# Two-layer modulated trunk: convolution, attention, dense feed-forward, then mixture of experts

A Trainium2 kernel in raw Bass, and a series of changes to it. Each change is traced through the code, then its result is given.

The tensor, scalar and vector engines walk the same list `steps`, and each issues its own part of a step; the engines meet only through counting semaphores. `sp` streams weight granules into a ring of 7 slots. For each granule that is split, the scalar engine writes a float32r copy to `w_hi`, the vector engine writes the remainder to `w_lo`, and the tensor engine forms three products from the parts. `take` hands out PSUM banks in rotation and, before a bank is reused, waits for the semaphore value stored in `holder`. After the steps, these engines and `sp` loop over expert items, each with 42 granules in the same ring.

## The inputs

The reference program's inputs, by name, type and shape:

~~~text
x: float32 [1, 256, 1024]
c: float32 [1, 1024]
w_ada: float32 [2, 1024, 6144]
b_ada: float32 [2, 6144]
w_in: float32 [2, 1024, 4608]
conv_dw_w: float32 [2, 31, 512]
conv_dw_b: float32 [2, 512]
conv_ln_g: float32 [2, 512]
conv_ln_b: float32 [2, 512]
w_conv_out: float32 [2, 512, 1024]
w_attn_out: float32 [2, 1024, 1024]
attn_sinks: float32 [2, 16]
w_o: float32 [2, 1024, 1024]
post_ln_g: float32 [2, 2, 1024]
post_ln_b: float32 [2, 2, 1024]
ffn_w1: float32 [1, 1024, 2816]
ffn_w3: float32 [1, 1024, 2816]
ffn_w2: float32 [1, 2816, 1024]
moe_router: float32 [1, 1024, 8]
moe_w1: float32 [1, 8, 1024, 3584]
moe_w3: float32 [1, 8, 1024, 3584]
moe_w2: float32 [1, 8, 3584, 1024]
~~~

## The kernel

This version passes the check below. Parts that the changes do not touch are left out, as marked.

~~~python
from contextlib import ExitStack
import concourse.bass as bass
from concourse import mybir
F32 = mybir.dt.float32
F32R = mybir.dt.float32r
I32 = mybir.dt.int32
ALU = mybir.AluOpType
ACT = mybir.ActivationFunctionType
AX = mybir.AxisListType
P = 128
D = 1024
KB = D // P
S = 256
TB = S // P
DEPTH = 2
HEADS, KV_HEADS, HD = 16, 4, 64
GRP = HEADS // KV_HEADS
CHUNK = 64
CONV = 512
CB = CONV // P
TAPS = 31
PAD = TAPS - 1
DFF = 2816
FT = 256
NFT = DFF // FT
E = 8
DFFE = 3584
ET = 512
NET = DFFE // ET
ALPHA = (2.0 * DEPTH) ** 0.25
EPS = 1e-5
FAR = -1e38
SLOTS = 7
GRAIN = 2048
AHEAD = 3
ITEM_GRAINS = 6 * NET
TAPS_STEP = 9
MAX_ITEMS = E + 3
C_BADA, C_LNG, C_LNB, C_C, C_CG, C_CB, C_DWB, C_DW = 0, 96, 128, 160, 168, 176, 184, 256
def mixing_steps(l):
    ada = [(0, i) for i in range(4, 10)] if l == 0 else [(1, 6), (1, 7)]
    main = [("u", l, 0), ("u", l, 1), ("kv", l, 0), ("q", l, 0), ("scores", l, 0), ("q", l, 1),
            ("normalise", l, 0), ("scores", l, 1), ("probsT", l, 0), ("gate", l, 0), ("normalise", l, 1), ("pv", l, 0),
            ("scores", l, 2), ("probsT", l, 1), ("gate", l, 1), ("normalise", l, 2), ("pv", l, 1),
            ("scores", l, 3), ("probsT", l, 2), ("gate", l, 2), ("normalise", l, 3), ("pv", l, 2),
            ("probsT", l, 3), ("gate", l, 3), ("pv", l, 3), ("convT", l, 0), ("attn_out", l, 0),
            ("normT", l, 0), ("gains", 2 * l, 0), ("conv_out", l, 0), ("attn_out", l, 1),
            ("w_o", l, 0), ("w_o", l, 1)]
    out = []
    for n, step in enumerate(main):
        fill = ada and step[0] in ("u", "kv", "q", "gate") and (n >= 2 or l == 0)
        if fill:
            al, ai = ada.pop(0)
            out += [("ada", al, ai), step, ("ada_cols", al, ai)]
        else:
            out.append(step)
    assert not ada
    return out
# ... lines 59 to 77 left out
SPLIT_STEPS = ("u", "q", "kv", "gate", "conv_out", "attn_out", "w_o", "ffn_up", "ffn_down")
def granules(steps):
    load = []
    for kind, l, i in steps:
        if kind == "ada" or kind in SPLIT_STEPS:
            load += [(kind, l, i, g) for g in range(1 if kind == "ffn_down" else 2)]
    return load
def up_at(f):
    return 0 if f == 0 else 6 * f - 2
def down_at(f):
    return 6 * f + 8 if f < NET - 1 else ITEM_GRAINS - 2
def trunk(nc, x, c, w_ada, b_ada, w_in, conv_dw_w, conv_dw_b, conv_ln_g, conv_ln_b, w_conv_out,
# ... lines 90 to 97 left out
    def landed(n):
        return n % SLOTS, 16 * (n // SLOTS + 1)
    with ExitStack() as ctx:
        def sb(name, shape, dt=F32):
            return ctx.enter_context(nc.sbuf_tensor(name, shape, dt))
        def sem(name):
            return ctx.enter_context(nc.semaphore(name))
# ... lines 105 to 142 left out
        ps = ctx.enter_context(nc.psum_tensor("ps", [P, 8, 512], F32))
# ... lines 144 to 212 left out
        ada_used = sem("ada_used")
        ada_cols_done = sem("ada_cols_done")
        mod_part_ready = sem("mod_part_ready")
        mod_raw_ready = sem("mod_raw_ready")
        scales_ready = sem("scales_ready")
        turn_done = sem("turn_done")
        hT_act = sem("hT_act")
        hT_dve = sem("hT_dve")
        in_hi_ready = sem("in_hi_ready")
        in_lo_ready = sem("in_lo_ready")
        o_hi_ready = sem("o_hi_ready")
        zT_hi_ready = sem("zT_hi_ready")
        zT_lo_ready = sem("zT_lo_ready")
        mg_hi_ready = sem("mg_hi_ready")
# ... lines 227 to 306 left out
        def rows_of(kind):
            return {"ffn_up": KB, "ffn_down": 2, "conv_out": 2}.get(kind, 4)
        def cut_in(v, k):
            return v.rearrange("p (k n) -> p k n", k=k)
# ... lines 311 to 313 left out
        def used(step):
            kind, l, i = step
            return split_no[(kind, l, i, 0 if kind == "ffn_down" else 1)] + 1
        def merged_at(kb):
            return (kb + CB) % KB
# ... lines 319 to 321 left out
        def _(pe):
            holder = [None] * 8
            turn, size = [0], [8]
            def take(key, freed_by, banks=None):
                if banks is None:
                    b = turn[0] % size[0]
                    turn[0] += 1
                else:
                    b = banks
                if holder[b] is not None:
                    pe.wait_ge(*holder[b])
                holder[b] = freed_by
                bank_of[key] = b
                return b
            def split(g):
                k = split_no[g]
                pe.wait_ge(lo_ready, k + 1)
                n = rows_of(g[0])
                return cut_in(w_hi[:, k % AHEAD, :], n), cut_in(w_lo[:, k % AHEAD, :], n)
            def product(to, stat, stat_at, mov, mov_at, start, stop):
                (sh, sl), (mh, ml) = stat, mov
                nc.tensor.matmul(to, sh[stat_at], mh[mov_at], start=start, stop=False, skip_group_check=True)
                nc.tensor.matmul(to, sh[stat_at], ml[mov_at], start=False, stop=False, skip_group_check=True)
                return nc.tensor.matmul(to, sl[stat_at], mh[mov_at], start=False, stop=stop, skip_group_check=True)
            whole = slice(None)
            layer_in, inner = (in_hi, in_lo), (mid_hi, mid_lo)
            def block(n, k=P):
                return slice(k * n, k * n + k)
# ... lines 350 to 356 left out
            pe.wait_ge(consts, 4)
            def ada(l, i):
                b = take(("ada", l, i), (mod_part_ready, 12 * l + i + 1))
                for r in range(2):
# ... lines 361 to 363 left out
                    for j in range(4):
                        mm = nc.tensor.matmul(ps[32 * j:32 * j + 32, b, :], c_wide[:, 4 * r + j, :], w[:, j, :],
                                              start=(r == 0), stop=(r == 1), tile_position=(0, 32 * j))
                    mm.then_inc(ada_used, 1)
            def ada_cols(l, i):
                n = 12 * l + i
# ... lines 370 to 375 left out
            def turn_stream(s, _):
                src = x_tok if s == 0 else xn
                if s == 0:
                    pe.wait_ge(x_in, 16)
                else:
                    pe.wait_ge(xn_ready, 2 * s)
                for j in range(4):
                    b = take(("turn", s, j), (hT_dve if j % 2 else hT_act, 4 * s + 2 * (j // 2) + 2))
                    for kb in (2 * j, 2 * j + 1):
                        for t in range(TB):
                            mm = nc.tensor.transpose(
                                ps[:, b, S * (kb % 2) + P * t:S * (kb % 2) + P * t + P],
                                src[:, t, P * kb:P * kb + P], ident[:, :])
                    mm.then_inc(turn_done, 1)
            def input_ready(l, kind, kb):
                if kind == "u":
                    pe.wait_ge(in_lo_ready, 8 * l + kb // 2 + 1)
                if kind == "attn_out":
                    pe.wait_ge(oT_ready, 4 * l + kb // 2 + 1)
# ... lines 395 to 419 left out
                                    start=first, stop=last)
                            mm = product(ps[:, bv, block(j, S)], layer_in, (whole, 4 * g + k, block(j)),
                                         w, (whole, k, slice(256, 512)), start=first, stop=last)
                    mm.then_inc(wts_used, 1)
            def scores(l, g):
                if g == 0:
                    pe.wait_ge(kv_ready, 5 * (l + 1))
                if g % 2 == 0:
                    pe.wait_ge(q_ready, 4 * l + g + 2)
                for i in range(GRP):
                    h = GRP * g + i
                    half = HD * (h % 2)
                    b = take(("scores", l, g, i), (biased, 16 * l + h + 1))
                    for t in range(TB):
                        mm = nc.tensor.matmul(ps[:, b, S * t:S * t + S],
                                              qT[half:half + HD, h // 2, P * t:P * t + P],
                                              kT[half:half + HD, g, :], start=True, stop=True)
                    mm.then_inc(scores_done, 1)
            def probs_turn(l, g):
                pe.wait_ge(probs_ready, 8 * (4 * l + g + 1))
                for i in range(GRP):
                    b = take(("probsT", l, g, i), (pT_ready, 16 * l + GRP * g + i + 1))
                    for n, (t, kb) in enumerate(((0, 0), (1, 0), (1, 1))):
                        mm = nc.tensor.transpose(ps[:, b, P * n:P * n + P],
                                                 probs_of[g % 2][:, 2 * i + t, P * kb:P * kb + P], ident[:, :])
                    mm.then_inc(probsT_done, 1)
            def pv(l, g):
                pe.wait_ge(pT_ready, 16 * l + GRP * (g + 1))
                b = take(("pv", l, g), (oT_ready, 4 * l + g + 1))
# ... lines 449 to 454 left out
                mm.then_inc(pv_done, 1)
            def conv_turn(l, _):
                pe.wait_ge(conv_step, CB * TAPS * (l + 1))
                for t in range(TB):
# ... lines 459 to 486 left out
            def attn_out(l, i):
                project("attn_out", lambda l, i, h: (gated_attn, 4 * l + 2 * i + h + 1), inner)(l, i)
# ... lines 489 to 501 left out
            def spread_gains(s, _):
                pe.wait_ge(diag_ready, s + 1)
                for h in range(2):
                    b = take(("gains", s, h), (gains_ready, 2 * s + h + 1))
                    mm = nc.tensor.matmul(ps[:, b, :], ones[:, :], lnbuf[:, 512 * h:512 * h + 512],
                                          start=True, stop=True)
                mm.then_inc(gains_done, 1)
# ... lines 509 to 535 left out
            def router(l, _):
                pe.wait_ge(router_split, 2)
                pe.wait_ge(in_lo_ready, 16)
                b = take(("router", 0), (mask_ready, 1))
                for t in range(TB):
# ... lines 541 to 557 left out
                  "gate": project("gate", lambda l, i, h: (gate_ready, 8 * l + 2 * i + h + 1)),
                  "kv": kv, "scores": scores, "probsT": probs_turn, "pv": pv, "convT": conv_turn,
                  "normT": norm_turn, "conv_out": conv_out, "attn_out": attn_out, "w_o": out_proj,
                  "gains": spread_gains, "ffn_up": ffn_up, "ffn_down": ffn_down, "router": router,
                  "ranks": ranks}
            for kind, l, i in steps:
                if kind == "normalise":
                    continue
                if kind == "ffn_up" and i == 0:
                    turn[0], size[0] = 0, 4
                if kind == "turn":
                    turn[0], size[0] = 0, 8
                do[kind](l, i)
            for b in range(8):
                if holder[b] is not None:
                    pe.wait_ge(*holder[b])
            def gather(n):
                pe.wait_ge(put_ready, 2 * n)
                for h in range(2):
                    for j in range(4):
                        kb = 4 * h + j
                        for t in range(TB):
                            mm = nc.tensor.matmul(ps[:, 5 + h, P * j:P * j + P], xn[:, t, P * kb:P * kb + P],
                                                  put[:, t, :], start=(t == 0), stop=(t == TB - 1))
                mm.then_inc(gather_done, 1)
            gather(1)
            pe.sem_inc(putT_done, 1)
            pe.sem_inc(scatter_done, 1)
            n_items = pe.value_load(items_i[0:1, 0:1], min_val=E, max_val=MAX_ITEMS)
            with pe.Fori(0, n_items) as it:
                def item_split(j, k):
                    pe.wait_ge(lo_ready, it * ITEM_GRAINS + (K0 + j + 1))
                    n = (K0 + j) % AHEAD
                    return cut_in(w_hi[:, n, :], k), cut_in(w_lo[:, n, :], k)
                def up(f):
                    for h in range(2):
                        for g in range(2):
                            w = item_split(up_at(f) + 2 * h + g, 4)
                            for k in range(4):
                                mm = product(ps[:, h, :], (hTi_hi, hTi_lo), (whole, 4 * g + k), w, (whole, k),
                                             start=(g == 0 and k == 0), stop=(g == 1 and k == 3))
                            mm.then_inc(wts_used, 1)
                def turn_hidden(f):
                    pe.wait_ge(hid_ready, it * NET + (NFT + f + 1))
                    for j in range(4):
                        mm = nc.tensor.transpose(ps[:, 2, block(j)], hid[:, block(j)], ident[:, :])
                    mm.then_inc(hidT_done, 1)
                def down(f):
                    pe.wait_ge(hid_lo_ready, it * NET + (NFT + f + 1))
                    if f == 0:
                        pe.wait_ge(y_item_ready, it * 2 + 1)
                    for g in range(2):
                        w = item_split(down_at(f) + g, 2)
                        for h in range(2):
                            for k in range(2):
                                mm = product(ps[:, 3 + h, :], (hidT_hi, hidT_lo), (whole, block(2 * g + k)),
                                             w, (whole, k, block(h, 512)),
                                             start=(f == 0 and g == 0 and k == 0),
                                             stop=(f == NET - 1 and g == 1 and k == 1))
                        mm.then_inc(wts_used, 1)
                pe.wait_ge(hTi_lo_ready, it + 1)
                for f in range(NET):
                    up(f)
                    if f == 0:
                        pe.wait_ge(y_added, it * 4 + 1)
                        pe.wait_ge(put_g_ready, it * 2 + 2)
                        for t in range(TB):
                            mm = nc.tensor.transpose(ps[:, 7, block(t)], put_g[:, t, :], ident[:, :])
                        mm.then_inc(putT_done, 1)
                    else:
                        down(f - 1)
                    turn_hidden(f)
                gather(it + 2)
                down(NET - 1)
                pe.wait_ge(putT_ready, it + 1)
                for n, (h, t) in enumerate(((0, 0), (0, 1), (1, 0), (1, 1))):
# ... lines 634 to 643 left out
        def _(act):
# ... lines 645 to 649 left out
            for j, r in enumerate((128, 64, 124, 124)):
                nc.scalar.copy(cols[:, P * j:P * j + r], ps[:, b, P * j:P * j + r]).then_inc(cols_ready, 1)
            act.wait_ge(cols_ready, 4)
            nc.scalar.activation(c_act[:, :], cols[:, C_C:C_C + KB], ACT.Silu).then_inc(c_ready, 1)
            def weights_done(step):
                act.wait_ge(wts_used, used(step))
            split_order = [g for g in load if g[0] != "ada"]
            def high(k):
                slot, value = landed(R0 + k - K0 if k >= K0 else ring_no[split_order[k]])
                act.wait_ge(slot_in[slot], value)
                if k >= AHEAD:
                    act.wait_ge(wts_used, k - AHEAD + 1)
                nc.scalar.copy(w_hi[:, k % AHEAD, :], ring[:, slot, :]).then_inc(hi_ready, 1)
            def ada(l, i):
                n = 12 * l + i
                act.wait_ge(ada_used, 2 * (n + 1))
                if n:
                    act.wait_ge(ada_cols_done, n)
                nc.scalar.copy(mod_part[:, :], ps[:, bank_of[("ada", l, i)], :]).then_inc(mod_part_ready, 1)
            def ada_cols(l, i):
                act.wait_ge(ada_cols_done, 12 * l + i + 1)
                nc.scalar.copy(mod_raw[:, l, 4 * i:4 * i + 4], ps[:, bank_of[("ada_cols", l, i)], 0:4])\
                    .then_inc(mod_raw_ready, 1)
            def turn_stream(s, _):
                act.wait_ge(scales_ready, s + 1)
                for j in range(4):
                    if j % 2 == 0:
                        act.wait_ge(turn_done, 4 * s + j + 1)
                        for kb in (2 * j, 2 * j + 1):
                            nc.scalar.activation(hT[:, kb, :], ps[:, bank_of[("turn", s, j)], S * (kb % 2):S * (kb % 2) + S],
                                                 ACT.Identity, bias=shift_c[:, s, kb:kb + 1],
                                                 scale=scale_c[:, s, kb:kb + 1]).then_inc(hT_act, 1)
                        act.wait_ge(hT_act, 4 * s + j + 2)
                    else:
                        act.wait_ge(hT_dve, 4 * s + j + 1)
                    nc.scalar.copy(in_hi[:, 2 * j:2 * j + 2, :], hT[:, 2 * j:2 * j + 2, :]).then_inc(in_hi_ready, 1)
            def u(l, i):
                if i == 1:
                    weights_done(("u", l, 1))
                    for h in range(2):
                        nc.scalar.activation(conv[:, 2 * h:2 * h + 2, :].rearrange("p a b -> p (a b)"),
                                             ps[:, bank_of[("u", l, 1, h)], :], ACT.Sigmoid).then_inc(sg_ready, 1)
            def q(l, i):
                weights_done(("q", l, i))
                for h in range(2):
                    kb = 4 * i + 2 * h
                    nc.scalar.mul(qT[:, kb:kb + 2, :].rearrange("p a b -> p (a b)"),
                                  ps[:, bank_of[("q", l, i, h)], :], HD ** -0.5).then_inc(q_ready, 1)
            def kv(l, _):
                weights_done(("kv", l, 0))
# ... lines 700 to 704 left out
                nc.scalar.copy(v_tok.rearrange("p a b -> p (a b)"), ps[:, bank_of[("kv", l, 1)], :])\
                    .then_inc(kv_ready, 1)
            def gate(l, i):
                weights_done(("gate", l, i))
                for h in range(2):
                    kb = 4 * i + 2 * h
                    nc.scalar.activation(gT[:, kb:kb + 2, :].rearrange("p a b -> p (a b)"),
                                         ps[:, bank_of[("gate", l, i, h)], :], ACT.Sigmoid).then_inc(gate_ready, 1)
            def scores(l, g):
                n = 4 * l + g
                pr = probs_of[g % 2]
                act.wait_ge(max_ready, n + 1)
                nc.scalar.activation(st_esink[:, g % 2, :], st_dsink[:, g % 2, :], ACT.Exp).then_inc(exp_ready, 1)
                for j in range(8):
                    nc.scalar.activation(pr[:, j, :], pr[:, j, :], ACT.Exp, bias=st_neg[:, g % 2, j:j + 1],
                                         accum_out=st_den[:, g % 2, j:j + 1]).then_inc(exp_ready, 1)
            def normalise(l, g):
                pr = probs_of[g % 2]
                act.wait_ge(rden_ready, 4 * l + g + 1)
                for j in range(8):
                    nc.scalar.mul(pr[:, j, :], pr[:, j, :], st_rden[:, g % 2, j:j + 1]).then_inc(probs_ready, 1)
            def probs_turn(l, g):
                n = 4 * l + g
                for i in range(GRP):
                    act.wait_ge(probsT_done, 4 * n + i + 1)
                    if i == 0 and n:
                        act.wait_ge(pv_done, n)
                    nc.scalar.copy(pT[:, i, :], ps[:, bank_of[("probsT", l, g, i)], 0:3 * P]).then_inc(pT_ready, 1)
            def pv(l, g):
                act.wait_ge(pv_done, 4 * l + g + 1)
                nc.scalar.copy(mid_hi[:, 2 * g:2 * g + 2, :].rearrange("p a b -> p (a b)"),
                               ps[:, bank_of[("pv", l, g)], :]).then_inc(o_hi_ready, 1)
            def conv_turn(l, _):
                for t in range(TB):
                    act.wait_ge(cvar_ready, 2 * l + t + 1)
                    nc.scalar.activation(sd[:, t:t + 1], mv[:, t, 1:2], ACT.Sqrt, bias=epsc[:, 0:1]).then_inc(csd_ready, 1)
            def norm_turn(l, _):
                for j in range(2):
                    act.wait_ge(normT_done, 2 * l + j + 1)
                    for cb in (2 * j, 2 * j + 1):
                        nc.scalar.activation(zT[:, cb, :], ps[:, bank_of[("normT", l, j)], S * (cb % 2):S * (cb % 2) + S],
                                             ACT.Silu, bias=cols[:, C_CB + CB * l + cb:C_CB + CB * l + cb + 1],
                                             scale=cols[:, C_CG + CB * l + cb:C_CG + CB * l + cb + 1]).then_inc(zT_ready, 1)
                    act.wait_ge(zT_ready, 4 * l + 2 * j + 2)
                    nc.scalar.copy(in_hi[:, 2 * j:2 * j + 2, :], zT[:, 2 * j:2 * j + 2, :]).then_inc(zT_hi_ready, 1)
            def merged_high(l, js):
                for j in js:
                    act.wait_ge(merged, 4 * l + j + 1)
                    to = merged_at(2 * j)
                    nc.scalar.copy(in_hi[:, to:to + 2, :], gT[:, 2 * j:2 * j + 2, :]).then_inc(mg_hi_ready, 1)
            def conv_out(l, _):
                merged_high(l, (0, 1))
            def attn_out(l, i):
                if i == 1:
                    merged_high(l, (2, 3))
            def spread_gains(s, _):
                act.wait_ge(gains_done, s + 1)
                if s:
                    act.wait_ge(y_gained, 4 * s)
                for h in range(2):
                    nc.scalar.copy(gains[:, 512 * h:512 * h + 512], ps[:, bank_of[("gains", s, h)], :])\
                        .then_inc(gains_ready, 1)
            def residual(s):
                for t in range(TB):
                    act.wait_ge(var_ready, 2 * s + t + 1)
                    nc.scalar.activation(sd[:, t:t + 1], mv[:, t, 1:2], ACT.Sqrt, bias=epsc[:, 0:1]).then_inc(sd_ready, 1)
            def out_proj(l, i):
                if i == 1:
                    residual(2 * l)
            def ffn_up(l, f):
# ... lines 775 to 777 left out
                nc.scalar.activation(gated_d[:, f % 2, :], ps[:, bank_of[("ffn_up", f, 0)], :], ACT.Silu)\
                    .then_inc(silu_ready, 1)
                act.wait_ge(hid_ready, f + 1)
                if f >= 2:
# ... lines 782 to 784 left out
            def ffn_down(l, f):
                if f == NFT - 1:
                    residual(1)
            def router(l, _):
                act.wait_ge(gap_ready, 1)
                nc.scalar.activation(route[:, 11, 0:2], route[:, 9, 0:2], ACT.Exp).then_inc(gap_exp, 1)
            do = {"ada": ada, "ada_cols": ada_cols, "turn": turn_stream, "u": u, "q": q, "kv": kv,
                  "gate": gate, "scores": scores, "normalise": normalise, "probsT": probs_turn, "pv": pv, "convT": conv_turn,
                  "normT": norm_turn, "conv_out": conv_out, "attn_out": attn_out, "gains": spread_gains, "w_o": out_proj,
                  "ffn_up": ffn_up, "ffn_down": ffn_down, "router": router}
            for kind, l, i in steps:
                if kind == "turn" and l == 0:
                    for k in range(AHEAD):
                        high(k)
# ... lines 799 to 807 left out
            def gathered():
                for j in range(4):
                    nc.scalar.activation(hTi[:, j, :], ps[:, 5, P * j:P * j + P], ACT.Identity,
                                         bias=shift_c[:, 3, j:j + 1], scale=scale_c[:, 3, j:j + 1]).then_inc(hTi_ready, 1)
            act.sem_inc(y_item_ready, 1)
            act.wait_ge(gather_done, 1)
            gathered()
            act.wait_ge(hTi_ready, 8)
            nc.scalar.copy(hTi_hi, hTi).then_inc(hTi_hi_ready, 1)
            n_items = act.value_load(items_i[0:1, 0:1], min_val=E, max_val=MAX_ITEMS)
            with act.Fori(0, n_items) as it:
                def item_high(j):
                    slot, value = landed(R0 + j)
                    act.wait_ge(slot_in[slot], it * (16 * ITEM_GRAINS // SLOTS) + value)
                    act.wait_ge(wts_used, it * ITEM_GRAINS + (K0 + j - AHEAD + 1))
                    nc.scalar.copy(w_hi[:, (K0 + j) % AHEAD, :], ring[:, slot, :]).then_inc(hi_ready, 1)
                for f in range(NET):
                    for g in range(3):
                        item_high(up_at(f) + g + AHEAD)
                    act.wait_ge(wts_used, it * ITEM_GRAINS + (K0 + up_at(f) + 4))
                    act.wait_ge(hid_ready, it * NET + (NFT + f))
                    nc.scalar.activation(gated, ps[:, 0, :], ACT.Silu).then_inc(silu_ready, 1)
                    item_high(up_at(f) + 3 + AHEAD)
# ... lines 831 to 841 left out
                act.wait_ge(hTi_ready, it * 8 + 16)
                nc.scalar.copy(hTi_hi, hTi).then_inc(hTi_hi_ready, 1)
                item_high(down_at(NET - 1) + AHEAD)
                act.wait_ge(wts_used, it * ITEM_GRAINS + (K0 + ITEM_GRAINS))
                for h in range(2):
                    nc.scalar.copy(y_item[:, 512 * h:512 * h + 512], ps[:, 3 + h, :]).then_inc(y_item_ready, 1)
                item_high(down_at(NET - 1) + 1 + AHEAD)
            residual(3)
        @block.vector
        def _(dve):
            count = [0]
            def link(ins):
                count[0] += 1
                ins.then_inc(dve_chain, 1)
                dve.wait_ge(dve_chain, count[0])
# ... lines 857 to 867 left out
            def weights_done(step):
                dve.wait_ge(wts_used, used(step))
            split_order = [g for g in load if g[0] != "ada"]
            def low(k):
                slot, _ = landed(R0 + k - K0 if k >= K0 else ring_no[split_order[k]])
                dve.wait_ge(hi_ready, k + 1)
                nc.vector.tensor_tensor(w_lo[:, k % AHEAD, :], ring[:, slot, :], w_hi[:, k % AHEAD, :].bitcast(F32),
                                        ALU.subtract).then_inc(lo_ready, 1)
            def turn_stream(s, _):
                dve.wait_ge(scales_ready, s + 1)
                for j in range(4):
                    if j % 2:
                        dve.wait_ge(turn_done, 4 * s + j + 1)
                        for kb in (2 * j, 2 * j + 1):
                            nc.vector.tensor_scalar(hT[:, kb, :], ps[:, bank_of[("turn", s, j)], S * (kb % 2):S * (kb % 2) + S],
                                                    scale_c[:, s, kb:kb + 1], shift_c[:, s, kb:kb + 1],
                                                    ALU.mult, ALU.add).then_inc(hT_dve, 1)
                for j in range(4):
                    dve.wait_ge(in_hi_ready, 4 * s + j + 1)
                    v = slice(2 * j, 2 * j + 2)
                    nc.vector.tensor_tensor(in_lo[:, v, :], hT[:, v, :], in_hi[:, v, :].bitcast(F32),
                                            ALU.subtract).then_inc(in_lo_ready, 1)
            def u(l, i):
                if i == 0:
                    link(nc.vector.memset(zp[:, :, 0:PAD], 0.0))
                    return
                for h in range(2):
                    dve.wait_ge(sg_ready, 2 * l + h + 1)
                    nc.vector.tensor_tensor(zp[:, 2 * h:2 * h + 2, PAD:PAD + S],
                                            ps[:, bank_of[("u", l, 0, h)], :].rearrange("p (a b) -> p a b", a=2),
                                            conv[:, 2 * h:2 * h + 2, :], ALU.mult).then_inc(z_ready, 1)
                dve.wait_ge(z_ready, 2 * (l + 1))
            def taps(l, a, z):
                base = CB * TAPS * l
                for n in range(a, z):
                    j, cb = n // CB, n % CB
                    col = C_DW + P * l + n
                    w = cols[:, col:col + 1]
                    if j == 0:
                        ins = nc.vector.tensor_scalar(conv[:, cb, :], zp[:, cb, 0:S], w,
                                                      cols[:, C_DWB + CB * l + cb:C_DWB + CB * l + cb + 1],
                                                      ALU.mult, ALU.add)
                    else:
                        dve.wait_ge(conv_step, base + n - CB + 1)
                        ins = nc.vector.scalar_tensor_tensor(out=conv[:, cb, :], in0=zp[:, cb, j:j + S], scalar=w,
                                                             in1=conv[:, cb, :], op0=ALU.mult, op1=ALU.add)
                    ins.then_inc(conv_step, 1)
            def scores(l, g):
                n = 4 * l + g
                pr = probs_of[g % 2]
                if l == 0 and g == 0:
                    dve.wait_ge(sinks_in, 16)
                for i in range(GRP):
                    h = GRP * g + i
                    dve.wait_ge(scores_done, 16 * l + h + 1)
                    if i == 0 and n >= 2:
                        dve.wait_ge(probsT_done, 4 * (n - 1))
                    if i == 0 and l and g == 0:
                        dve.wait_ge(x_ready, 4)
                    slope = 2.0 ** (-8.0 * (h + 1) / HEADS)
                    nc.vector.scalar_tensor_tensor(out=pr[:, 2 * i:2 * i + 2, :].rearrange("p a b -> p (a b)"),
                                                   in0=nd, scalar=slope,
                                                   in1=ps[:, bank_of[("scores", l, g, i)], :],
                                                   op0=ALU.mult, op1=ALU.add).then_inc(biased, 1)
                dve.wait_ge(biased, 4 * (n + 1))
                sk = sinks[:, HEADS * l + GRP * g:HEADS * l + GRP * (g + 1)].unsqueeze(2).to_broadcast([P, GRP, TB])
                by_head = lambda v: v[:, g % 2, :].rearrange("p (a b) -> p a b", a=GRP)
                link(nc.vector.tensor_reduce(st_max[:, g % 2, :], pr, AX.X, ALU.max))
                link(nc.vector.tensor_tensor(by_head(st_max), by_head(st_max), sk, ALU.max))
                link(nc.vector.tensor_scalar(st_neg[:, g % 2, :], st_max[:, g % 2, :], -1.0, None, ALU.mult))
                nc.vector.tensor_tensor(by_head(st_dsink), sk, by_head(st_max), ALU.subtract).then_inc(max_ready, 1)
            def one_over_sum(l, g):
                n = 4 * l + g
                dve.wait_ge(exp_ready, 9 * (n + 1))
                link(nc.vector.tensor_tensor(st_den[:, g % 2, :], st_den[:, g % 2, :], st_esink[:, g % 2, :], ALU.add))
                nc.vector.reciprocal(st_rden[:, g % 2, :], st_den[:, g % 2, :]).then_inc(rden_ready, 1)
# ... lines 944 to 983 left out
            def merge(l, j):
                dve.wait_ge(gated_attn, 4 * l + j + 1)
                dve.wait_ge(gated_conv, 4 * l + j + 1)
                v = gT[:, 2 * j:2 * j + 2, :]
                nc.vector.tensor_tensor(v, v, gT[:, KB + 2 * j:KB + 2 * j + 2, :], ALU.add).then_inc(merged, 1)
# ... lines 989 to 1033 left out
            def out_proj(l, i):
                add_y(2 * l, i, ((y_part, 5 * l + i + 1), (wts_used, used(("w_o", l, i)))))
                if i == 1:
                    normalise_x(2 * l)
# ... lines 1038 to 1049 left out
            def ffn_down(l, f):
                if f == NFT - 1:
                    add_y(1, 0, ((y_part, 3), (y_part, 4)))
                    add_y(1, 1, ((y_part, 5), (wts_used, used(("ffn_down", 0, NFT - 1)))))
                    normalise_x(1)
# ... lines 1055 to 1114 left out
                        link(nc.vector.tensor_scalar(item_pos[:, t, E + m:E + m + 1], route[:, 5, 0:1], -float(P),
                                                     None, ALU.add))
                        link(nc.vector.tensor_tensor(route[:, 4, 0:E], pick, route[:, 14, E * t:E * t + E], ALU.mult))
                        link(nc.vector.tensor_reduce(item_gate[:, t, E + m:E + m + 1], route[:, 4, 0:E], AX.X, ALU.add))
                nc.vector.tensor_copy(items_i[:, :], items_f[:, :]).then_inc(items_ready, 1)
                nc.vector.memset(y_sum, 0.0).then_inc(y_added, 1)
            do = {"turn": turn_stream, "u": u, "scores": scores, "normalise": one_over_sum, "pv": pv,
                  "convT": conv_turn, "normT": norm_turn, "attn_out": attn_out, "conv_out": conv_out,
                  "w_o": out_proj, "ffn_up": ffn_up, "ffn_down": ffn_down, "router": router, "ranks": ranks}
            tap = [0]
            for kind, l, i in steps:
                if kind == "turn" and l == 0:
                    for k in range(AHEAD):
                        low(k)
                mine = [k for g, k in split_no.items() if g[:3] == (kind, l, i) and k + AHEAD < K0]
                def ahead(k):
                    if kind in ("kv", "q", "gate"):
                        n = min(tap[0] + TAPS_STEP, CB * TAPS)
                        taps(l, tap[0], n)
                        tap[0] = n
                    low(k + AHEAD)
                for k in mine[:-1]:
                    ahead(k)
                if kind in do:
                    do[kind](l, i)
                for k in mine[-1:]:
                    ahead(k)
# ... lines 1142 to 1144 left out
            def place(col):
                for t in range(TB):
                    nc.vector.tensor_scalar(put[:, t, :], slot_no, item_pos[:, t, bass.ds(col, 1)] if not isinstance(col, int)
                                            else item_pos[:, t, col:col + 1], None, ALU.is_equal).then_inc(put_ready, 1)
            def gathered():
                for j in range(4, 8):
                    nc.vector.tensor_scalar(hTi[:, j, :], ps[:, 6, P * (j - 4):P * (j - 4) + P],
                                            scale_c[:, 3, j:j + 1], shift_c[:, 3, j:j + 1],
                                            ALU.mult, ALU.add).then_inc(hTi_ready, 1)
            def gathered_low():
                nc.vector.tensor_tensor(hTi_lo, hTi, hTi_hi.bitcast(F32), ALU.subtract).then_inc(hTi_lo_ready, 1)
            place(0)
            for k in range(K0, K0 + AHEAD):
# ... lines 1158 to 1163 left out
            with dve.Fori(0, n_items) as it:
                def item_low(j):
                    slot = (R0 + j) % SLOTS
                    n = (K0 + j) % AHEAD
                    dve.wait_ge(hi_ready, it * ITEM_GRAINS + (K0 + j + 1))
                    nc.vector.tensor_tensor(w_lo[:, n, :], ring[:, slot, :], w_hi[:, n, :].bitcast(F32),
                                            ALU.subtract).then_inc(lo_ready, 1)
                dve.wait_ge(gather_done, it + 1)
                place(it + 1)
# ... lines 1173 to 1216 left out
            def link(ins):
                count[0] += 1
                ins.then_inc(pool_chain, 1)
                pool.wait_ge(pool_chain, count[0])
# ... lines 1221 to 1234 left out
            def bias_c(l, i):
                return cols[:, C_BADA + 48 * l + i * KB:C_BADA + 48 * l + (i + 1) * KB]
# ... lines 1237 to 1299 left out
        def _(sp):
            sp.dma_start(rows[0:96, 0, :], b_ada.rearrange("l (r p) -> (l r) p", p=P)).then_inc(rows_in, 16)
            sp.dma_start(rows[96:128, 0, :], post_ln_g.rearrange("l s (r p) -> (l s r) p", p=P)).then_inc(rows_in, 16)
            sp.dma_start(rows[0:32, 1, :], post_ln_b.rearrange("l s (r p) -> (l s r) p", p=P)).then_inc(rows_in, 16)
            sp.dma_start(rows[32:40, 1, :], c.rearrange("a (r p) -> (a r) p", p=P)).then_inc(rows_in, 16)
            sp.dma_start(rows[40:48, 1, :], conv_ln_g.rearrange("l (r p) -> (l r) p", p=P)).then_inc(rows_in, 16)
            sp.dma_start(rows[48:56, 1, :], conv_ln_b.rearrange("l (r p) -> (l r) p", p=P)).then_inc(rows_in, 16)
            sp.dma_start(rows[56:64, 1, :], conv_dw_b.rearrange("l (r p) -> (l r) p", p=P)).then_inc(rows_in, 16)
            for l in range(DEPTH):
                for h in range(2):
                    r = conv_dw_w[l].rearrange("j (r p) -> (j r) p", p=P)[62 * h:62 * h + 62, :]
                    sp.dma_start(rows[62 * h:62 * h + 62, 2 + l, :], r).then_inc(rows_in, 16)
            for n, g in enumerate(load):
                if n >= SLOTS:
                    old = load[n - SLOTS]
                    if old[0] == "ada":
                        sp.wait_ge(ada_used, ada_no[old] + 1)
                    else:
                        sp.wait_ge(lo_ready, split_no[old] + 1)
                if n == 6:
                    sp.dma_start(x_tok[:, :, :], x[0].rearrange("(t p) d -> p t d", p=P)).then_inc(x_in, 16)
                sp.dma_start(cut_in(ring[:, n % SLOTS, :], rows_of(g[0])), source(g)).then_inc(slot_in[n % SLOTS], 16)
            order = [None] * ITEM_GRAINS
            for f in range(NET):
                for g in range(2):
                    order[up_at(f) + g] = (moe1, f, g)
                    order[up_at(f) + 2 + g] = (moe3, f, g)
                    order[down_at(f) + g] = (moe2, f, g)
            def fetch(it, e, j):
                w, f, g = order[j % ITEM_GRAINS]
                if j < SLOTS and load[R0 + j - SLOTS][0] == "ada":
                    sp.wait_ge(ada_used, ada_no[load[R0 + j - SLOTS]] + 1)
                sp.wait_ge(lo_ready, it * ITEM_GRAINS + (K0 + j - SLOTS + 1))
                if w is moe2:
                    src = w[bass.ds(e, 1), :, 4 * f + 2 * g:4 * f + 2 * g + 2, :]
                else:
                    src = w[bass.ds(e, 1), :, 4 * g:4 * g + 4, ET * f:ET * f + ET]
                slot = (R0 + j) % SLOTS
                sp.dma_start(cut_in(ring[:, slot, :], 2 if w is moe2 else 4),
                             src.rearrange("a p k n -> (a p) k n")).then_inc(slot_in[slot], 16)
            with sp.Fori(0, E) as it:
                for j in range(ITEM_GRAINS):
                    fetch(it, it, j)
            sp.wait_ge(items_ready, 1)
            n_items = sp.value_load(items_i[0:1, 0:1], min_val=E, max_val=MAX_ITEMS)
            with sp.If(n_items > E):
# ... lines 1346 to 1351 left out
            for t in range(TB):
                sp.wait_ge(out_ready, t + 1)
                sp.dma_start(out[0, P * t:P * t + P, :], xn[:, t, :]).then_inc(out_done, 16)
            sp.wait_ge(out_done, 16 * TB)
_INS = ['x', 'c', 'w_ada', 'b_ada', 'w_in', 'conv_dw_w', 'conv_dw_b', 'conv_ln_g', 'conv_ln_b', 'w_conv_out',
        'w_attn_out', 'attn_sinks', 'w_o', 'post_ln_g', 'post_ln_b', 'ffn_w1', 'ffn_w3', 'ffn_w2', 'moe_router',
        'moe_w1', 'moe_w3', 'moe_w2']
_OUTS = [((1, 256, 1024), 'float32')]
def kernel(**inputs):
# ... lines 1361 to 1366 left out
    for name in _INS:
        a = _np.ascontiguousarray(inputs[name])
        arrays[f"in_{name}_dram"] = a
        args.append(nc.dram_tensor(f"in_{name}_dram", a.shape, _mybir.dt.from_np(a.dtype), kind="ExternalInput").ap())
    for i, (shape, dtype) in enumerate(_OUTS):
        dt = _mybir.dt.from_np(_np.dtype(dtype))
        args.append(nc.dram_tensor(f"out_{i}_dram", shape, dt, kind="ExternalOutput").ap())
# ... lines 1374 to 1378 left out
~~~

## The check

Each version is built for the chip and then run in the instruction-level simulator with its race detector on. The run must end, and the outputs must be finite and agree with the reference within bounds. A version can fail by a data race (a PSUM bank conflict among them), a semaphore race, a deadlock, NaN or inf, wrong values, a read of memory that it has not written, or a refusal by the build. The simulator fills memory that was never written with NaN and refuses most reads of bytes that still belong to an earlier tile.

## Change 1, to the kernel above

~~~diff
--- before.py
+++ after.py
@@ -40,9 +40,9 @@
 def mixing_steps(l):
     ada = [(0, i) for i in range(4, 10)] if l == 0 else [(1, 6), (1, 7)]
     main = [("u", l, 0), ("u", l, 1), ("kv", l, 0), ("q", l, 0), ("scores", l, 0), ("q", l, 1),
-            ("normalise", l, 0), ("scores", l, 1), ("probsT", l, 0), ("gate", l, 0), ("normalise", l, 1), ("pv", l, 0),
-            ("scores", l, 2), ("probsT", l, 1), ("gate", l, 1), ("normalise", l, 2), ("pv", l, 1),
-            ("scores", l, 3), ("probsT", l, 2), ("gate", l, 2), ("normalise", l, 3), ("pv", l, 2),
+            ("scores", l, 1), ("probsT", l, 0), ("gate", l, 0), ("pv", l, 0),
+            ("scores", l, 2), ("probsT", l, 1), ("gate", l, 1), ("pv", l, 1),
+            ("scores", l, 3), ("probsT", l, 2), ("gate", l, 2), ("pv", l, 2),
             ("probsT", l, 3), ("gate", l, 3), ("pv", l, 3), ("convT", l, 0), ("attn_out", l, 0),
             ("normT", l, 0), ("gains", 2 * l, 0), ("conv_out", l, 0), ("attn_out", l, 1),
             ("w_o", l, 0), ("w_o", l, 1)]
@@ -380,7 +380,7 @@
                 else:
                     pe.wait_ge(xn_ready, 2 * s)
                 for j in range(4):
-                    b = take(("turn", s, j), (hT_dve if j % 2 else hT_act, 4 * s + 2 * (j // 2) + 2))
+                    b = take(("turn", s, j), (in_lo_ready, 4 * s + j + 1))
                     for kb in (2 * j, 2 * j + 1):
                         for t in range(TB):
                             mm = nc.tensor.transpose(
@@ -561,8 +561,6 @@
                   "gains": spread_gains, "ffn_up": ffn_up, "ffn_down": ffn_down, "router": router,
                   "ranks": ranks}
             for kind, l, i in steps:
-                if kind == "normalise":
-                    continue
                 if kind == "ffn_up" and i == 0:
                     turn[0], size[0] = 0, 4
                 if kind == "turn":
@@ -718,13 +716,12 @@
                 for j in range(8):
                     nc.scalar.activation(pr[:, j, :], pr[:, j, :], ACT.Exp, bias=st_neg[:, g % 2, j:j + 1],
                                          accum_out=st_den[:, g % 2, j:j + 1]).then_inc(exp_ready, 1)
-            def normalise(l, g):
+            def probs_turn(l, g):
+                n = 4 * l + g
                 pr = probs_of[g % 2]
-                act.wait_ge(rden_ready, 4 * l + g + 1)
+                act.wait_ge(rden_ready, n + 1)
                 for j in range(8):
                     nc.scalar.mul(pr[:, j, :], pr[:, j, :], st_rden[:, g % 2, j:j + 1]).then_inc(probs_ready, 1)
-            def probs_turn(l, g):
-                n = 4 * l + g
                 for i in range(GRP):
                     act.wait_ge(probsT_done, 4 * n + i + 1)
                     if i == 0 and n:
@@ -789,7 +786,7 @@
                 act.wait_ge(gap_ready, 1)
                 nc.scalar.activation(route[:, 11, 0:2], route[:, 9, 0:2], ACT.Exp).then_inc(gap_exp, 1)
             do = {"ada": ada, "ada_cols": ada_cols, "turn": turn_stream, "u": u, "q": q, "kv": kv,
-                  "gate": gate, "scores": scores, "normalise": normalise, "probsT": probs_turn, "pv": pv, "convT": conv_turn,
+                  "gate": gate, "scores": scores, "probsT": probs_turn, "pv": pv, "convT": conv_turn,
                   "normT": norm_turn, "conv_out": conv_out, "attn_out": attn_out, "gains": spread_gains, "w_o": out_proj,
                   "ffn_up": ffn_up, "ffn_down": ffn_down, "router": router}
             for kind, l, i in steps:
@@ -1118,7 +1115,7 @@
                         link(nc.vector.tensor_reduce(item_gate[:, t, E + m:E + m + 1], route[:, 4, 0:E], AX.X, ALU.add))
                 nc.vector.tensor_copy(items_i[:, :], items_f[:, :]).then_inc(items_ready, 1)
                 nc.vector.memset(y_sum, 0.0).then_inc(y_added, 1)
-            do = {"turn": turn_stream, "u": u, "scores": scores, "normalise": one_over_sum, "pv": pv,
+            do = {"turn": turn_stream, "u": u, "scores": scores, "probsT": one_over_sum, "pv": pv,
                   "convT": conv_turn, "normT": norm_turn, "attn_out": attn_out, "conv_out": conv_out,
                   "w_o": out_proj, "ffn_up": ffn_up, "ffn_down": ffn_down, "router": router, "ranks": ranks}
             tap = [0]
@@ -1128,11 +1125,11 @@
                         low(k)
                 mine = [k for g, k in split_no.items() if g[:3] == (kind, l, i) and k + AHEAD < K0]
                 def ahead(k):
+                    low(k + AHEAD)
                     if kind in ("kv", "q", "gate"):
                         n = min(tap[0] + TAPS_STEP, CB * TAPS)
                         taps(l, tap[0], n)
                         tap[0] = n
-                    low(k + AHEAD)
                 for k in mine[:-1]:
                     ahead(k)
                 if kind in do:
~~~

The change drops the separate `normalise` steps, does their work inside the `probsT` steps, frees the `turn` banks on `in_lo_ready`, and runs `low` before `taps` in `ahead`. Two things are to be checked: whether `in_lo_ready` at `4 * s + j + 1` implies every read of that bank is done, and whether `one_over_sum` and `probs_turn` finish with `st_den` and `probs_of` before a later group's `scores` overwrites them.

For even `j` the scalar engine reads the bank in two activations on `hT_act`, four per stream, and waits `hT_act` at `4 * s + j + 2`, the second read, before its copy to `in_hi`. For odd `j` the vector engine reads the bank twice on `hT_dve`, and the scalar engine waits for `4 * s + j + 1`. Only that copy raises `in_hi_ready`, and the subtraction that brings `in_lo_ready` to `4 * s + j + 1` waits for `in_hi_ready` at the same number. Both reads lie behind the value.

Buffers alternate on `g % 2`, so group `n = 4 * l + g` meets group `n - 2`. The vector engine's `scores` waits `probsT_done` at `4 * (n - 1)`, reached with the four increments of `n - 2`. Those waited for `probs_ready` at `8 * (n - 1)`, and the eight scalings for `rden_ready` at `n - 1`, posted by the reciprocal that reads `st_den`. The scalar engine rewrites `st_den` only after `max_ready` at `n + 1`, posted after all this. `("probsT", l, 0)` stands before `("scores", l, 2)`, and `("probsT", l, 1)` before `("scores", l, 3)`, so no engine waits on a later step for these buffers. `taps` waits only for the vector engine's own `conv_step`, and `low` keeps its wait for `hi_ready`, so their swap opens no race and no circle.

Verdict: it passes the check.

Result: the version passed the check.

## Change 2, on top of change 1

~~~diff
--- before.py
+++ after.py
@@ -380,7 +380,7 @@
                 else:
                     pe.wait_ge(xn_ready, 2 * s)
                 for j in range(4):
-                    b = take(("turn", s, j), (in_lo_ready, 4 * s + j + 1))
+                    b = take(("turn", s, j), (hT_dve if j % 2 else hT_act, 4 * s + 2 * (j // 2) + 2))
                     for kb in (2 * j, 2 * j + 1):
                         for t in range(TB):
                             mm = nc.tensor.transpose(
~~~

The change makes `turn_stream` on the tensor engine free its banks on `hT_act` or `hT_dve`, by the parity of `j`, instead of on `in_lo_ready`. Two things are to be checked: whether the value `4 * s + 2 * (j // 2) + 2` is reached only after both reads of the bank, and whether the engine that increments the chosen semaphore is the only reader of that bank.

`hT_act` is raised once by each activation in the scalar engine's `turn_stream`, two for `j = 0` and two for `j = 2`, so four per stream. `hT_dve` is raised once by each `tensor_scalar` of the vector engine, two for `j = 1` and two for `j = 3`. The term `2 * (j // 2) + 2` is 2, 2, 4, 4 for the four blocks. In each case that is the count after the second half, `kb = 2 * j + 1`, of the same block has been read.

In `turn_stream` the scalar engine reads `ps` only under `if j % 2 == 0:`, the vector engine only under `if j % 2:`. The copy to `in_hi` and the subtraction for `in_lo` take their inputs from `hT` and `in_hi`, not from the bank. Each bank thus has one reading engine, the one whose semaphore `take` stores in `holder[b]` and awaits before the bank is written again. The data derived from the bank stay guarded apart from this: `input_ready` waits `in_lo_ready` at `8 * l + kb // 2 + 1` before `u` uses them.

Verdict: it passes the check.

Result: the version passed the check.

## Change 3, on top of change 1

~~~diff
--- before.py
+++ after.py
@@ -216,8 +216,7 @@
         mod_raw_ready = sem("mod_raw_ready")
         scales_ready = sem("scales_ready")
         turn_done = sem("turn_done")
-        hT_act = sem("hT_act")
-        hT_dve = sem("hT_dve")
+        hT_ready = sem("hT_ready")
         in_hi_ready = sem("in_hi_ready")
         in_lo_ready = sem("in_lo_ready")
         o_hi_ready = sem("o_hi_ready")
@@ -423,9 +422,8 @@
                     mm.then_inc(wts_used, 1)
             def scores(l, g):
                 if g == 0:
+                    pe.wait_ge(q_ready, 4 * (l + 1))
                     pe.wait_ge(kv_ready, 5 * (l + 1))
-                if g % 2 == 0:
-                    pe.wait_ge(q_ready, 4 * l + g + 2)
                 for i in range(GRP):
                     h = GRP * g + i
                     half = HD * (h % 2)
@@ -671,16 +669,11 @@
             def turn_stream(s, _):
                 act.wait_ge(scales_ready, s + 1)
                 for j in range(4):
-                    if j % 2 == 0:
-                        act.wait_ge(turn_done, 4 * s + j + 1)
-                        for kb in (2 * j, 2 * j + 1):
-                            nc.scalar.activation(hT[:, kb, :], ps[:, bank_of[("turn", s, j)], S * (kb % 2):S * (kb % 2) + S],
-                                                 ACT.Identity, bias=shift_c[:, s, kb:kb + 1],
-                                                 scale=scale_c[:, s, kb:kb + 1]).then_inc(hT_act, 1)
-                        act.wait_ge(hT_act, 4 * s + j + 2)
-                    else:
-                        act.wait_ge(hT_dve, 4 * s + j + 1)
-                    nc.scalar.copy(in_hi[:, 2 * j:2 * j + 2, :], hT[:, 2 * j:2 * j + 2, :]).then_inc(in_hi_ready, 1)
+                    act.wait_ge(turn_done, 4 * s + j + 1)
+                    for kb in (2 * j, 2 * j + 1):
+                        nc.scalar.activation(in_hi[:, kb, :], ps[:, bank_of[("turn", s, j)], S * (kb % 2):S * (kb % 2) + S],
+                                             ACT.Identity, bias=shift_c[:, s, kb:kb + 1],
+                                             scale=scale_c[:, s, kb:kb + 1]).then_inc(in_hi_ready, 1)
             def u(l, i):
                 if i == 1:
                     weights_done(("u", l, 1))
@@ -716,12 +709,13 @@
                 for j in range(8):
                     nc.scalar.activation(pr[:, j, :], pr[:, j, :], ACT.Exp, bias=st_neg[:, g % 2, j:j + 1],
                                          accum_out=st_den[:, g % 2, j:j + 1]).then_inc(exp_ready, 1)
+            def normalise(l, g):
+                pr = probs_of[g % 2]
+                act.wait_ge(rden_ready, 4 * l + g + 1)
+                for j in range(8):
+                    nc.scalar.mul(pr[:, j, :], pr[:, j, :], st_rden[:, g % 2, j:j + 1]).then_inc(probs_ready, 1)
             def probs_turn(l, g):
                 n = 4 * l + g
-                pr = probs_of[g % 2]
-                act.wait_ge(rden_ready, n + 1)
-                for j in range(8):
-                    nc.scalar.mul(pr[:, j, :], pr[:, j, :], st_rden[:, g % 2, j:j + 1]).then_inc(probs_ready, 1)
                 for i in range(GRP):
                     act.wait_ge(probsT_done, 4 * n + i + 1)
                     if i == 0 and n:
@@ -872,18 +866,19 @@
                                         ALU.subtract).then_inc(lo_ready, 1)
             def turn_stream(s, _):
                 dve.wait_ge(scales_ready, s + 1)
-                for j in range(4):
-                    if j % 2:
+                for j in range(5):
+                    if j < 4:
                         dve.wait_ge(turn_done, 4 * s + j + 1)
                         for kb in (2 * j, 2 * j + 1):
                             nc.vector.tensor_scalar(hT[:, kb, :], ps[:, bank_of[("turn", s, j)], S * (kb % 2):S * (kb % 2) + S],
                                                     scale_c[:, s, kb:kb + 1], shift_c[:, s, kb:kb + 1],
-                                                    ALU.mult, ALU.add).then_inc(hT_dve, 1)
-                for j in range(4):
-                    dve.wait_ge(in_hi_ready, 4 * s + j + 1)
-                    v = slice(2 * j, 2 * j + 2)
-                    nc.vector.tensor_tensor(in_lo[:, v, :], hT[:, v, :], in_hi[:, v, :].bitcast(F32),
-                                            ALU.subtract).then_inc(in_lo_ready, 1)
+                                                    ALU.mult, ALU.add).then_inc(hT_ready, 1)
+                    if j:
+                        v = slice(2 * j - 2, 2 * j)
+                        dve.wait_ge(in_hi_ready, 8 * s + 2 * j)
+                        dve.wait_ge(hT_ready, 8 * s + 2 * j)
+                        nc.vector.tensor_tensor(in_lo[:, v, :], hT[:, v, :], in_hi[:, v, :].bitcast(F32),
+                                                ALU.subtract).then_inc(in_lo_ready, 1)
             def u(l, i):
                 if i == 0:
                     link(nc.vector.memset(zp[:, :, 0:PAD], 0.0))
@@ -1324,8 +1319,6 @@
                     order[down_at(f) + g] = (moe2, f, g)
             def fetch(it, e, j):
                 w, f, g = order[j % ITEM_GRAINS]
-                if j < SLOTS and load[R0 + j - SLOTS][0] == "ada":
-                    sp.wait_ge(ada_used, ada_no[load[R0 + j - SLOTS]] + 1)
                 sp.wait_ge(lo_ready, it * ITEM_GRAINS + (K0 + j - SLOTS + 1))
                 if w is moe2:
                     src = w[bass.ds(e, 1), :, 4 * f + 2 * g:4 * f + 2 * g + 2, :]
~~~

The change has the scalar engine write `in_hi` directly from PSUM, computes all of `hT` on the vector engine under `hT_ready`, splits `normalise` out of `probs_turn`, and drops the `ada_used` wait in `fetch`. Two things are to be checked: whether `probs_ready` reaches the values that the tensor engine's `probs_turn` awaits, and whether `hT_ready` and `in_hi_ready` order the reads that form `in_lo`.

In the version it starts from, `mixing_steps` lists no `normalise` step and the scalar engine's `do` has no such key. The diff moves the eight `nc.scalar.mul` calls into `normalise` and adds neither, so `probs_ready` stays at 0 while the tensor engine's `probs_turn` awaits 8. A circle closes even sooner: `scores` at `g == 0` awaits `q_ready` at `4 * (l + 1)`, but `("q", l, 0)` supplies only two, and the tensor engine issues `("q", l, 1)` after that wait. Both faults lie behind the first `turn`, as does the bare refill in `fetch`.

In that `turn`, both engines post two increments per `j`, eight per stream, and the subtraction awaits both at `8 * s + 2 * j` for block `j - 1`. Those counts order the reads that form `in_lo`.

The reads of `ps` are not ordered. For `s = 0`, `j = 0` the activations and the `tensor_scalar` each await only `scales_ready` and `turn_done` at 1, and both read bank 0 on all 128 partitions. The Trainium skill's page "PSUM — Partial Sum Buffer" counts two engines on one bank and quadrant as a collision, reads included. The first block already conflicts.

Verdict: it fails with a data race.

Result: the version failed with a data race.

~~~text
PsumBankConflict: PSUM bank conflict (core 0): DVE READ(ps) and the earlier Activation READ(ps) both use PSUM bank 0, partitions 0-31, and nothing orders them: the earlier instruction is Activation instruction #20 and engine DVE is only synchronized with Activation instructions through #18. Two engines may not access one 2048-byte PSUM bank within the same 32-partition quadrant at the same time, reads included and whether or not their bytes overlap (here partitions 0-127 on Activation and 0-127 on DVE): the bank is one single-ported RAM per partition and the hardware does not arbitrate. On trn2 the NEFF runs to completion and NRT reports TRAINIUM_NC_ERROR_TYPE_PSUM_COLLISION (NRT_EXEC_COMPLETED_WITH_ERR, code 1004), a colliding read can return corrupted data and a colliding Activation or DVE write is mostly dropped; measured for every pairing of a PE write, an Activation read or write and a DVE read or write in one block, clean across quadrants and across banks. Order the two with a semaphore wait, or put them on different banks. (neuron-cc's scheduler fences such pairs, in a pass concourse does not run; Tile serializes the accesses to each PSUM bank.)
[cut]
~~~

## Change 4, to the kernel above

~~~diff
--- before.py
+++ after.py
@@ -718,13 +718,12 @@
                 for j in range(8):
                     nc.scalar.activation(pr[:, j, :], pr[:, j, :], ACT.Exp, bias=st_neg[:, g % 2, j:j + 1],
                                          accum_out=st_den[:, g % 2, j:j + 1]).then_inc(exp_ready, 1)
-            def normalise(l, g):
+            def probs_turn(l, g):
+                n = 4 * l + g
                 pr = probs_of[g % 2]
-                act.wait_ge(rden_ready, 4 * l + g + 1)
+                act.wait_ge(rden_ready, n + 1)
                 for j in range(8):
                     nc.scalar.mul(pr[:, j, :], pr[:, j, :], st_rden[:, g % 2, j:j + 1]).then_inc(probs_ready, 1)
-            def probs_turn(l, g):
-                n = 4 * l + g
                 for i in range(GRP):
                     act.wait_ge(probsT_done, 4 * n + i + 1)
                     if i == 0 and n:
@@ -789,7 +788,7 @@
                 act.wait_ge(gap_ready, 1)
                 nc.scalar.activation(route[:, 11, 0:2], route[:, 9, 0:2], ACT.Exp).then_inc(gap_exp, 1)
             do = {"ada": ada, "ada_cols": ada_cols, "turn": turn_stream, "u": u, "q": q, "kv": kv,
-                  "gate": gate, "scores": scores, "normalise": normalise, "probsT": probs_turn, "pv": pv, "convT": conv_turn,
+                  "gate": gate, "scores": scores, "probsT": probs_turn, "pv": pv, "convT": conv_turn,
                   "normT": norm_turn, "conv_out": conv_out, "attn_out": attn_out, "gains": spread_gains, "w_o": out_proj,
                   "ffn_up": ffn_up, "ffn_down": ffn_down, "router": router}
             for kind, l, i in steps:
@@ -1118,7 +1117,7 @@
                         link(nc.vector.tensor_reduce(item_gate[:, t, E + m:E + m + 1], route[:, 4, 0:E], AX.X, ALU.add))
                 nc.vector.tensor_copy(items_i[:, :], items_f[:, :]).then_inc(items_ready, 1)
                 nc.vector.memset(y_sum, 0.0).then_inc(y_added, 1)
-            do = {"turn": turn_stream, "u": u, "scores": scores, "normalise": one_over_sum, "pv": pv,
+            do = {"turn": turn_stream, "u": u, "scores": scores, "probsT": one_over_sum, "pv": pv,
                   "convT": conv_turn, "normT": norm_turn, "attn_out": attn_out, "conv_out": conv_out,
                   "w_o": out_proj, "ffn_up": ffn_up, "ffn_down": ffn_down, "router": router, "ranks": ranks}
             tap = [0]
@@ -1327,8 +1326,6 @@
                     order[down_at(f) + g] = (moe2, f, g)
             def fetch(it, e, j):
                 w, f, g = order[j % ITEM_GRAINS]
-                if j < SLOTS and load[R0 + j - SLOTS][0] == "ada":
-                    sp.wait_ge(ada_used, ada_no[load[R0 + j - SLOTS]] + 1)
                 sp.wait_ge(lo_ready, it * ITEM_GRAINS + (K0 + j - SLOTS + 1))
                 if w is moe2:
                     src = w[bass.ds(e, 1), :, 4 * f + 2 * g:4 * f + 2 * g + 2, :]
~~~

The change moves the scaling of the probabilities into `probs_turn`, runs `one_over_sum` at the `probsT` steps, and drops the `ada_used` wait in `fetch`. Two things are to be checked: whether every ring slot that `fetch` refills is free of pending `ada` reads under the `lo_ready` wait alone, and whether each engine's loop handles the `normalise` steps still in `steps` with `rden_ready` and `probs_ready` posted in order.

`granules` gives each `ada` step two entries in `load`, and `split_order` drops them, so `lo_ready` never counts them; `ada_used` does. `mixing_steps(1)` carries only `(1, 6)` and `(1, 7)`. The scalar engine awaits `ada_used` at `2 * (n + 1)` with `n = 12 * l + i`, so `(1, 8)` to `(1, 11)` follow in that order. The experts come through `fetch`, so these eight granules end `load`.

The last trip of `for n, g in enumerate(load):` awaits `load[R0 - 8]`, the first half of `("ada", 1, 8)`. `fetch` with `j = 0` then refills the slot of `load[R0 - 7]`, the second half, after `lo_ready` at `K0 - 6` alone. The matmuls with `r == 1` still use that slot, and nothing holds the DMA into `ring` behind them: a write races with a read.

The `normalise` steps do nothing now: the tensor engine skips them by `continue`, the vector engine by `if kind in do`, and the scalar engine's `do` lacked `"ranks"` all along, so its loop must pass over kinds without an entry. At `probsT`, `one_over_sum` posts `rden_ready` after `exp_ready` at `9 * (n + 1)`, and eight scalings post `probs_ready` up to the awaited `8 * (4 * l + g + 1)`. That place holds.

Verdict: it fails with a data race.

Result: the version failed with a data race.

~~~text
RaceCondition: Single-core race (core 0)
WRITE(ring) without proper synchronization with prior op READ(ring) which is PE instruction #4407, but this WRITE is only synchronized with PE instructions through #4406. The current op is SDMA packets on HWDGE queue of SP (qSPDynamicHW) engines 0,1,2,3,4,5,6,7,8,9,10,11,12,13,14,15 (#149 on engine 0).
Prior Instruction I-4959 :  PE Matmult wait:S[slot_in4]>=304 out=[dt.float32@ps_set+512:[[4096, 32], [1, 512]]] in=[dt.float32@ring_set+8192:[[14336, 128], [1, 512]], dt.float32@c_wide_set+128:[[256, 128], [1, 32]]] start_tensor_calc=False stop_tensor_calc=True tile_size=(128, 32) tile_position=(0, 0) 
[cut]
~~~

## Change 5, on top of change 1

~~~diff
--- before.py
+++ after.py
@@ -216,8 +216,7 @@
         mod_raw_ready = sem("mod_raw_ready")
         scales_ready = sem("scales_ready")
         turn_done = sem("turn_done")
-        hT_act = sem("hT_act")
-        hT_dve = sem("hT_dve")
+        hT_ready = sem("hT_ready")
         in_hi_ready = sem("in_hi_ready")
         in_lo_ready = sem("in_lo_ready")
         o_hi_ready = sem("o_hi_ready")
@@ -423,9 +422,8 @@
                     mm.then_inc(wts_used, 1)
             def scores(l, g):
                 if g == 0:
+                    pe.wait_ge(q_ready, 4 * (l + 1))
                     pe.wait_ge(kv_ready, 5 * (l + 1))
-                if g % 2 == 0:
-                    pe.wait_ge(q_ready, 4 * l + g + 2)
                 for i in range(GRP):
                     h = GRP * g + i
                     half = HD * (h % 2)
@@ -671,16 +669,11 @@
             def turn_stream(s, _):
                 act.wait_ge(scales_ready, s + 1)
                 for j in range(4):
-                    if j % 2 == 0:
-                        act.wait_ge(turn_done, 4 * s + j + 1)
-                        for kb in (2 * j, 2 * j + 1):
-                            nc.scalar.activation(hT[:, kb, :], ps[:, bank_of[("turn", s, j)], S * (kb % 2):S * (kb % 2) + S],
-                                                 ACT.Identity, bias=shift_c[:, s, kb:kb + 1],
-                                                 scale=scale_c[:, s, kb:kb + 1]).then_inc(hT_act, 1)
-                        act.wait_ge(hT_act, 4 * s + j + 2)
-                    else:
-                        act.wait_ge(hT_dve, 4 * s + j + 1)
-                    nc.scalar.copy(in_hi[:, 2 * j:2 * j + 2, :], hT[:, 2 * j:2 * j + 2, :]).then_inc(in_hi_ready, 1)
+                    act.wait_ge(turn_done, 4 * s + j + 1)
+                    for kb in (2 * j, 2 * j + 1):
+                        nc.scalar.activation(in_hi[:, kb, :], ps[:, bank_of[("turn", s, j)], S * (kb % 2):S * (kb % 2) + S],
+                                             ACT.Identity, bias=shift_c[:, s, kb:kb + 1],
+                                             scale=scale_c[:, s, kb:kb + 1]).then_inc(in_hi_ready, 1)
             def u(l, i):
                 if i == 1:
                     weights_done(("u", l, 1))
@@ -878,12 +871,13 @@
                         for kb in (2 * j, 2 * j + 1):
                             nc.vector.tensor_scalar(hT[:, kb, :], ps[:, bank_of[("turn", s, j)], S * (kb % 2):S * (kb % 2) + S],
                                                     scale_c[:, s, kb:kb + 1], shift_c[:, s, kb:kb + 1],
-                                                    ALU.mult, ALU.add).then_inc(hT_dve, 1)
-                for j in range(4):
-                    dve.wait_ge(in_hi_ready, 4 * s + j + 1)
-                    v = slice(2 * j, 2 * j + 2)
-                    nc.vector.tensor_tensor(in_lo[:, v, :], hT[:, v, :], in_hi[:, v, :].bitcast(F32),
-                                            ALU.subtract).then_inc(in_lo_ready, 1)
+                                                    ALU.mult, ALU.add).then_inc(hT_ready, 1)
+                    if j:
+                        v = slice(2 * j - 2, 2 * j)
+                        dve.wait_ge(in_hi_ready, 8 * s + 2 * j)
+                        dve.wait_ge(hT_ready, 8 * s + 2 * j)
+                        nc.vector.tensor_tensor(in_lo[:, v, :], hT[:, v, :], in_hi[:, v, :].bitcast(F32),
+                                                ALU.subtract).then_inc(in_lo_ready, 1)
             def u(l, i):
                 if i == 0:
                     link(nc.vector.memset(zp[:, :, 0:PAD], 0.0))
@@ -1324,8 +1318,6 @@
                     order[down_at(f) + g] = (moe2, f, g)
             def fetch(it, e, j):
                 w, f, g = order[j % ITEM_GRAINS]
-                if j < SLOTS and load[R0 + j - SLOTS][0] == "ada":
-                    sp.wait_ge(ada_used, ada_no[load[R0 + j - SLOTS]] + 1)
                 sp.wait_ge(lo_ready, it * ITEM_GRAINS + (K0 + j - SLOTS + 1))
                 if w is moe2:
                     src = w[bass.ds(e, 1), :, 4 * f + 2 * g:4 * f + 2 * g + 2, :]
~~~

The change has the scalar engine write `in_hi` directly from PSUM, replaces `hT_act` and `hT_dve` with `hT_ready`, forms `in_lo` inside the vector loop, and drops the `ada_used` wait in `fetch`. Two things are to be checked: whether each slot that `fetch` refills has no pending `ada` read, and whether the vector loop fills `hT` and raises `hT_ready` as its waits and all of `in_lo` require.

`fetch` now waits only for `lo_ready`, which `low` raises for split granules. `mixing_steps(1)` stops at `(1, 7)`, so `(1, 8)` to `(1, 11)` end `load`, and `ada_used` reports their reads. `fetch` refills the slots of the last seven of these granules unguarded. `sp` reaches `fetch` only after its whole loop over `load`, far behind the first `turn`.

In the vector loop `if j % 2:` still guards the reads, so `hT_ready` gains two at `j = 1` and two at `j = 3`. At `j = 1` the wait for 2 is met by blocks 2 and 3, while the subtraction takes blocks 0 and 1, which this stream never filled. At `j = 2` the wait asks for 4 with 2 posted, and the next posts stand behind it on the same engine.

Before that wait, at `s = 0`, `j = 1`, the vector engine's `tensor_scalar` and the scalar engine's new activations each await only `scales_ready` at 1 and `turn_done` at 2 and read bank 1 on all partitions. No semaphore separates them, and the Trainium skill's page "PSUM — Partial Sum Buffer" names such read pairs a collision. This comes first, ahead also of `scores` and its early `q_ready` wait.

Verdict: it fails with a data race.

Result: the version failed with a data race.

~~~text
PsumBankConflict: PSUM bank conflict (core 0): DVE READ(ps) and the earlier Activation READ(ps) both use PSUM bank 1, partitions 0-31, and nothing orders them: the earlier instruction is Activation instruction #22 and engine DVE is only synchronized with Activation instructions through #18. Two engines may not access one 2048-byte PSUM bank within the same 32-partition quadrant at the same time, reads included and whether or not their bytes overlap (here partitions 0-127 on Activation and 0-127 on DVE): the bank is one single-ported RAM per partition and the hardware does not arbitrate. On trn2 the NEFF runs to completion and NRT reports TRAINIUM_NC_ERROR_TYPE_PSUM_COLLISION (NRT_EXEC_COMPLETED_WITH_ERR, code 1004), a colliding read can return corrupted data and a colliding Activation or DVE write is mostly dropped; measured for every pairing of a PE write, an Activation read or write and a DVE read or write in one block, clean across quadrants and across banks. Order the two with a semaphore wait, or put them on different banks. (neuron-cc's scheduler fences such pairs, in a pass concourse does not run; Tile serializes the accesses to each PSUM bank.)
[cut]
~~~
